# Query-latent RMS norm: how the squares of the two c_q halves are combined, across the tensor, scalar and Pool engines

A Trainium2 kernel in raw Bass, reviewed for correctness before it was run.

## The reference

~~~python
import math
import jax, jax.numpy as jnp
from jax import lax
import numpy as np
D_MODEL = 1024
BATCH = 1
SEQ = 512
DEPTH = 2
BLOCK_Q = 128
EPS = 1e-6
SB_HEADS = 8
SB_HEAD_DIM = 64
MLA_HEADS = 8
MLA_Q_LORA = 256
MLA_KV_LORA = 128
MLA_NOPE = 64
MLA_ROPE = 32
MLA_V = 64
ROPE_THETA = 10000.0
DSA_HEADS = 8
DSA_HEAD_DIM = 64
IDX_HEADS = 8
IDX_DIM = 32
TOPK_MAX = 256
REL_BUCKETS = 32
REL_MAX_DIST = 128
N_BRANCH = 3
BRANCH_WIDTH = 512
IN_SIZES = (SB_HEADS * SB_HEAD_DIM, SB_HEADS * SB_HEAD_DIM, SB_HEADS * SB_HEAD_DIM,
            MLA_Q_LORA, MLA_KV_LORA, MLA_ROPE,
            DSA_HEADS * DSA_HEAD_DIM, DSA_HEAD_DIM, DSA_HEAD_DIM,
            IDX_HEADS * IDX_DIM, IDX_DIM, IDX_HEADS,
            BRANCH_WIDTH, BRANCH_WIDTH, BRANCH_WIDTH,
            N_BRANCH * D_MODEL)
D_IN = sum(IN_SIZES)
kernel_name = 'hybrid_sb_mla_dsa_gated_block'
def _split_points(sizes):
    pts, acc = [], 0
    for s in sizes[:-1]:
        acc += s
        pts.append(acc)
    return pts
def rms_norm(x, g):
    xf = x.astype(jnp.float32)
    y = xf * lax.rsqrt(jnp.mean(xf * xf, axis=-1, keepdims=True) + EPS)
    return (y * g.astype(jnp.float32)).astype(x.dtype)
def apply_rope(x, cos, sin):
    xf = x.astype(jnp.float32)
    x1, x2 = xf[..., : MLA_ROPE // 2], xf[..., MLA_ROPE // 2:]
    return jnp.concatenate([x1 * cos - x2 * sin, x2 * cos + x1 * sin], axis=-1).astype(x.dtype)
def t5_bucket(dist):
    n = jnp.maximum(dist, 0)
    exact = REL_BUCKETS // 2
    nf = jnp.maximum(n, 1).astype(jnp.float32)
    large = exact + (jnp.log(nf / exact) / math.log(REL_MAX_DIST / exact)
                     * (REL_BUCKETS - exact)).astype(jnp.int32)
    large = jnp.minimum(large, REL_BUCKETS - 1)
    return jnp.where(n < exact, n, large)
def stick_breaking_attention(q, k, v):
    B, S, H, dh = q.shape
    kf, vf = k.astype(jnp.float32), v.astype(jnp.float32)
    key_idx = jnp.arange(S)
    def block(n):
        start = n * BLOCK_Q
        qb = lax.dynamic_slice_in_dim(q, start, BLOCK_Q, axis=1).astype(jnp.float32)
        z = jnp.einsum('bqhd,bkhd->bhqk', qb, kf) * (dh ** -0.5)
        q_idx = start + jnp.arange(BLOCK_Q)
        mask = key_idx[None, :] < q_idx[:, None]
        log_1m = jnp.where(mask, jax.nn.log_sigmoid(-z), 0.0)
        csum = jnp.cumsum(log_1m, axis=-1)
        log_a = jax.nn.log_sigmoid(z) + csum[..., -1:] - csum
        a = jnp.where(mask, jnp.exp(log_a), 0.0)
        return jnp.einsum('bhqk,bkhd->bqhd', a, vf)
    out = lax.map(block, jnp.arange(S // BLOCK_Q))
    return out.transpose(1, 0, 2, 3, 4).reshape(B, S, H * dh).astype(q.dtype)
def causal_softmax_attention(q, k, v, scale):
    B, S, H, _ = q.shape
    dv = v.shape[-1]
    kf, vf = k.astype(jnp.float32), v.astype(jnp.float32)
    key_idx = jnp.arange(S)
    def block(n):
        start = n * BLOCK_Q
        qb = lax.dynamic_slice_in_dim(q, start, BLOCK_Q, axis=1).astype(jnp.float32)
        logits = jnp.einsum('bqhd,bkhd->bhqk', qb, kf) * scale
        q_idx = start + jnp.arange(BLOCK_Q)
        mask = key_idx[None, :] <= q_idx[:, None]
        p = jax.nn.softmax(jnp.where(mask, logits, -jnp.inf), axis=-1)
        return jnp.einsum('bhqk,bkhd->bqhd', p, vf)
    out = lax.map(block, jnp.arange(S // BLOCK_Q))
    return out.transpose(1, 0, 2, 3, 4).reshape(B, S, H * dv).astype(q.dtype)
_gather_rows = jax.vmap(lambda a, i: a[i])
def dsa_attention(q, k, v, ix_q, ix_k, ix_w, positions, rel_bias):
    B, S, H, dh = q.shape
    topk = min(TOPK_MAX, S // 4)
    ixk = ix_k.astype(jnp.float32)
    key_idx = jnp.arange(S)
    def block(n):
        start = n * BLOCK_Q
        q_idx = start + jnp.arange(BLOCK_Q)
        iq = lax.dynamic_slice_in_dim(ix_q, start, BLOCK_Q, axis=1).astype(jnp.float32)
        iw = lax.dynamic_slice_in_dim(ix_w, start, BLOCK_Q, axis=1).astype(jnp.float32)
        s_idx = jax.nn.relu(jnp.einsum('bqhd,bkd->bqhk', iq, ixk) * (IDX_DIM ** -0.5))
        score = jnp.einsum('bqh,bqhk->bqk', iw * (IDX_HEADS ** -0.5), s_idx)
        score = jnp.where(key_idx[None, None, :] <= q_idx[None, :, None], score, -jnp.inf)
        _, sel = lax.top_k(score, topk)
        valid = sel <= q_idx[None, :, None]
        kg = _gather_rows(k, sel).astype(jnp.float32)
        vg = _gather_rows(v, sel).astype(jnp.float32)
        qb = lax.dynamic_slice_in_dim(q, start, BLOCK_Q, axis=1).astype(jnp.float32)
        logits = jnp.einsum('bqhd,bqkd->bqhk', qb, kg) * (dh ** -0.5)
        pq = lax.dynamic_slice_in_dim(positions, start, BLOCK_Q, axis=1)
        pk = _gather_rows(positions, sel)
        bias = rel_bias.astype(jnp.float32)[t5_bucket(pq[:, :, None] - pk)]
        logits = logits + jnp.moveaxis(bias, -1, 2)
        p = jax.nn.softmax(jnp.where(valid[:, :, None, :], logits, -jnp.inf), axis=-1)
        return jnp.einsum('bqhk,bqkd->bqhd', p, vg)
    out = lax.map(block, jnp.arange(S // BLOCK_Q))
    return out.transpose(1, 0, 2, 3, 4).reshape(B, S, H * dh).astype(q.dtype)
def hybrid_layer(x, positions, cos, sin, norm_g, w_in, q_norm_g, kv_norm_g, w_uq, w_ukv,
                 mla_q_g, mla_k_g, dsa_q_g, dsa_k_g, rel_bias, gate_b, w_branch, w_out):
    B, S, D = x.shape
    h = rms_norm(x, norm_g)
    proj = h @ w_in
    (sa_q, sa_k, sa_v, c_q, c_kv, k_pe, ds_q, ds_k, ds_v, ix_q, ix_k, ix_w,
     z_a, z_b, z_c, g) = jnp.split(proj, _split_points(IN_SIZES), axis=-1)
    y_a = stick_breaking_attention(sa_q.reshape(B, S, SB_HEADS, SB_HEAD_DIM),
                                   sa_k.reshape(B, S, SB_HEADS, SB_HEAD_DIM),
                                   sa_v.reshape(B, S, SB_HEADS, SB_HEAD_DIM))
    q_b = (rms_norm(c_q, q_norm_g) @ w_uq).reshape(B, S, MLA_HEADS, MLA_NOPE + MLA_ROPE)
    kv_b = (rms_norm(c_kv, kv_norm_g) @ w_ukv).reshape(B, S, MLA_HEADS, MLA_NOPE + MLA_V)
    k_nope, v_b = kv_b[..., :MLA_NOPE], kv_b[..., MLA_NOPE:]
    k_b = jnp.concatenate([k_nope, jnp.broadcast_to(k_pe[:, :, None, :], (B, S, MLA_HEADS, MLA_ROPE))], axis=-1)
    q_b = rms_norm(q_b, mla_q_g)
    k_b = rms_norm(k_b, mla_k_g)
    c4, s4 = cos[:, :, None, :], sin[:, :, None, :]
    q_b = jnp.concatenate([q_b[..., :MLA_NOPE], apply_rope(q_b[..., MLA_NOPE:], c4, s4)], axis=-1)
    k_b = jnp.concatenate([k_b[..., :MLA_NOPE], apply_rope(k_b[..., MLA_NOPE:], c4, s4)], axis=-1)
    y_b = causal_softmax_attention(q_b, k_b, v_b, (MLA_NOPE + MLA_ROPE) ** -0.5)
    y_c = dsa_attention(rms_norm(ds_q.reshape(B, S, DSA_HEADS, DSA_HEAD_DIM), dsa_q_g),
                        rms_norm(ds_k, dsa_k_g), ds_v,
                        ix_q.reshape(B, S, IDX_HEADS, IDX_DIM), ix_k, ix_w,
                        positions, rel_bias)
    branches = jnp.stack([y_a * jax.nn.silu(z_a), y_b * jax.nn.silu(z_b), y_c * jax.nn.silu(z_c)], axis=2)
    up = jnp.einsum('bsnc,ncd->bsnd', branches, w_branch)
    gates = jax.nn.sigmoid(g.reshape(B, S, N_BRANCH, D) + gate_b)
    merged = jnp.sum(gates * up, axis=2)
    return x + merged @ w_out
def setup_inputs(seed: int = 0) -> dict:
    key = jax.random.key(seed)
    ks = jax.random.split(key, 17)
    f32 = jnp.float32
    def nrm(k, shape, scale):
        return jax.random.normal(k, shape, f32) * scale
    def gain(k, shape):
        return 1.0 + 0.02 * jax.random.normal(k, shape, f32)
    x = jax.random.normal(ks[0], (BATCH, SEQ, D_MODEL), f32)
    offset = jax.random.randint(ks[1], (BATCH, 1), 0, 1024, dtype=jnp.int32)
    positions = offset + jnp.arange(SEQ, dtype=jnp.int32)[None, :]
    return {
        'x': x,
        'positions': positions,
        'norm_g': gain(ks[2], (DEPTH, D_MODEL)),
        'w_in': nrm(ks[3], (DEPTH, D_MODEL, D_IN), D_MODEL ** -0.5),
        'mla_q_norm_g': gain(ks[4], (DEPTH, MLA_Q_LORA)),
        'mla_kv_norm_g': gain(ks[5], (DEPTH, MLA_KV_LORA)),
        'mla_w_uq': nrm(ks[6], (DEPTH, MLA_Q_LORA, MLA_HEADS * (MLA_NOPE + MLA_ROPE)), MLA_Q_LORA ** -0.5),
        'mla_w_ukv': nrm(ks[7], (DEPTH, MLA_KV_LORA, MLA_HEADS * (MLA_NOPE + MLA_V)), MLA_KV_LORA ** -0.5),
        'mla_q_g': gain(ks[8], (DEPTH, MLA_NOPE + MLA_ROPE)),
        'mla_k_g': gain(ks[9], (DEPTH, MLA_NOPE + MLA_ROPE)),
        'dsa_q_g': gain(ks[10], (DEPTH, DSA_HEAD_DIM)),
        'dsa_k_g': gain(ks[11], (DEPTH, DSA_HEAD_DIM)),
        'rel_bias': nrm(ks[12], (REL_BUCKETS, DSA_HEADS), 0.5),
        'gate_b': nrm(ks[13], (DEPTH, N_BRANCH, D_MODEL), 0.02),
        'w_branch': nrm(ks[14], (DEPTH, N_BRANCH, BRANCH_WIDTH, D_MODEL), BRANCH_WIDTH ** -0.5),
        'w_out': nrm(ks[15], (DEPTH, D_MODEL, D_MODEL), D_MODEL ** -0.5),
    }
def reference(x, positions, norm_g, w_in, mla_q_norm_g, mla_kv_norm_g, mla_w_uq, mla_w_ukv,
              mla_q_g, mla_k_g, dsa_q_g, dsa_k_g, rel_bias, gate_b, w_branch, w_out):
    half = MLA_ROPE // 2
    inv_freq = ROPE_THETA ** (-(jnp.arange(half, dtype=jnp.float32) * 2.0) / MLA_ROPE)
    ang = positions.astype(jnp.float32)[..., None] * inv_freq
    cos, sin = jnp.cos(ang), jnp.sin(ang)
    for l in range(DEPTH):
        x = hybrid_layer(x, positions, cos, sin, norm_g[l], w_in[l], mla_q_norm_g[l], mla_kv_norm_g[l],
                         mla_w_uq[l], mla_w_ukv[l], mla_q_g[l], mla_k_g[l], dsa_q_g[l], dsa_k_g[l],
                         rel_bias, gate_b[l], w_branch[l], w_out[l])
    return x
_drawn_inputs = setup_inputs
def setup_inputs(seed=0):
    import zlib
    import numpy as np
    out = dict(_drawn_inputs(seed))
    spreads = {}
    factors = {'norm_g': 3.956,
     'mla_q_norm_g': 8.0,
     'mla_kv_norm_g': 8.0,
     'mla_q_g': 8.0,
     'mla_k_g': 8.0,
     'dsa_q_g': 8.0,
     'dsa_k_g': 8.0,
     'gate_b': 8.0}
    for name, (base, spread) in spreads.items():
        noise = np.random.default_rng([zlib.crc32(name.encode()), seed]).standard_normal(out[name].shape)
        drawn = base * np.exp(spread * noise) if base else spread * noise
        out[name] = __import__('jax').numpy.asarray(drawn.astype(out[name].dtype))
    for name, factor in factors.items():
        out[name] = (out[name] * factor).astype(out[name].dtype)
    return out
~~~

## The kernel before

This version passed the check below.

Parts that the change does not touch are left out, as marked.

~~~python
from contextlib import ExitStack
import math
import numpy as np
import concourse.bass as bass
from concourse import mybir
ALU = mybir.AluOpType
ACT = mybir.ActivationFunctionType
F32 = mybir.dt.float32
F32R = mybir.dt.float32r
BF16 = mybir.dt.bfloat16
I32 = mybir.dt.int32
AX_X = mybir.AxisListType.X
P = 128
D = 1024
S = 512
DEPTH = 2
KT = D // P
ST = S // P
HEADS = 8
HD = 64
NOPE, ROPE = 64, 32
QK = NOPE + ROPE
Q_LORA, KV_LORA = 256, 128
IDX_DIM = 32
TOPK = min(256, S // 4)
BUCKETS, MAX_DIST = 32, 128
BW = 512
EPS = 1e-6
THETA = 10000.0
SIZES = dict(sa_q=512, sa_k=512, sa_v=512, c_q=Q_LORA, c_kv=KV_LORA, k_pe=ROPE, ds_q=512, ds_k=HD,
             ds_v=HD, ix_q=HEADS * IDX_DIM, ix_k=IDX_DIM, ix_w=HEADS, z=3 * BW, g=3 * D)
COL = {}
# ... lines 33 to 36 left out
SLAB = 2 * P
SMALL = P
MASKED = -1e30
TAKEN = -3e38
CLIP = 30.0
STICK_SCALE = HD ** -0.5
OFF = [P * (t * (t + 1) // 2) for t in range(ST)]
SOFF = [P * (t * ST - t * (t - 1) // 2) for t in range(ST)]
STRIPS = P * ST * (ST + 1) // 2
# ... lines 46 to 52 left out
def constants():
# ... lines 54 to 69 left out
    cols[:, 0] = np.tile(bucket_thresholds(), P // BUCKETS)
    cols[64:, 1] = np.tile(inv, 4)
# ... lines 72 to 75 left out
N_MATS = 6
# ... lines 77 to 85 left out
SLABS = slab_plan()
NS = len(SLABS)
SLAB_NO = {n: i for i, n in enumerate(SLABS)}
RAW, RING = 2, 2
INDEX_UNITS = [(h, t) for h in range(HEADS) for t in range(1, ST)]
N_STICK = HEADS * ST
N_SOFT = 2 * HEADS * ST
S_RING, T_RING = 2, 2
T_LAG, AV_LAG = 3, 5
DVE_SLABS = SLABS[1:]
PR, ODD = 4, 3
N_MLA = N_SOFT // 2
DSA_STEPS = N_MLA // 2
DSA_T, DSA_AV, DSA_RING = 2, 3, 8
HI_Z = {1: ("z0_0", 0, 1), 7: ("z0_1", 0), 9: ("z0_1", 1)}
LO_Z = {2: ("z0_0", 0), 3: ("z0_0", 1), 8: ("z0_1", 0), 10: ("z0_1", 1)}
FILL_Z = {5: (0, 1), 7: (1, 3), 9: (3, 5), 11: (5, 6), 13: (6, 7), 15: (7, 8)}
FILL = ["c_kv", "sa_q2", "ds_k", "sa_q3", "sa_k2", "ds_q0", "sa_k3", "ds_q1", "c_q0", "c_q1", "ds_q2", "ds_q3"]
NORMED = [t for t in FILL if not t.startswith("sa")]
STEPS = N_STICK // 2
HALF_AT = {}
for _k in range(2 * len(FILL)):
    HALF_AT[2 * (_k // 3) + _k % 3 // 2, "abb"[_k % 3]] = (FILL[_k // 2], _k % 2)
DONE = {at: tile for at, (tile, part) in HALF_AT.items() if part}
NORM_AT = {at[0] + 1: tile for at, tile in DONE.items() if tile in NORMED}
EARLY = [tile for at, tile in DONE.items() if at[1] == "a" and tile in NORMED]
SPLIT_AT = {4: "sa_k1", 5: "ds_q0", 9: "c_q", 11: "ds_q1", 14: "uq", 16: "ukv"}
CQ_SPLIT = 14
SEQ = (2, 3, 0, 1)
BIAS_OUT = 4
GROUPS = S // 16
REACH_RING = 12
G_AT = {"k_pe": (0, 4), "ix_q0": (4, 8), "ix_q1": (8, 11), "sa_q0a": (11, 14), "sa_q0b": (14, 17), "sa_q1a": (17, 20),
        "sa_q1b": (20, 23), "sa_k0a": (23, 26), "sa_k0b": (26, 29), "sa_k1a": (29, 32)}
N_GAINS = 8
K_RING = 4
# ... lines 122 to 139 left out
def build(nc, x, positions, norm_g, w_in, q_norm_g, kv_norm_g, w_uq, w_ukv, mla_q_g, mla_k_g,
# ... lines 141 to 144 left out
    with ctx:
        def signal(name):
            signals[name] = Signal(ctx.enter_context(nc.semaphore(name)), name, known, layer)
# ... lines 148 to 150 left out
        ctx.enter_context(nc.sbuf_tensor("arena", [P, arena_bytes // 4], F32))
# ... lines 152 to 218 left out
        LAST_NORM = FILL[-1]
# ... lines 220 to 273 left out
        bank = [ctx.enter_context(nc.psum_tensor(f"bank{i}", [P, S], F32)) for i in range(8)]
        NORM, Y = 6, 7
# ... lines 276 to 353 left out
        TILE = {t: i for i, t in enumerate(dense_tiles)}
        FIRST_GATE = TILE["z0_1"]
        GATE_RING = (FIRST_GATE % 2, 1 - FIRST_GATE % 2, 4, 5)
# ... lines 357 to 651 left out
        WEIGHTS = 4
# ... lines 653 to 667 left out
        def _(pe):
# ... lines 669 to 675 left out
            def bias_groups(a, b):
                for G in range(a, b):
# ... lines 678 to 684 left out
                    for g in range(4 * G, 4 * G + 4):
                        r = slice(32 * (g % 4), 32 * (g % 4) + 32)
                        pe.wait_ge(*(reach_pool if on_pool(g) else reach_ready).of(0, g))
                        if g == 0:
                            pe.wait_ge(*pool_work.of(0, "step 2"))
                        for part in range(3):
                            mm = pe.matmul(bank[i][r, 0:w], step_b[:, part, :], reach_tile(g)[:, 0:w], start=part == 0,
# ... lines 692 to 706 left out
            for layer.l in range(DEPTH):
# ... lines 708 to 712 left out
                def tile_bank(tile):
# ... lines 714 to 721 left out
                    return dbank(tile)
                def three(out_ap, terms, start=True, stop=True):
                    n = len(terms)
                    for i, (lh, ll, rh, rl) in enumerate(terms):
# ... lines 726 to 772 left out
                def index_scores(group):
                    for u in range(4 * group, 4 * group + 4):
# ... lines 775 to 780 left out
                        pe.matmul(ix_bank(u)[:, 0:P * (t + 1)], ix_q[:, h, t * P:(t + 1) * P],
                                  ix_k[:, 0:P * (t + 1)], start=True, stop=True).then_inc(*ix_mm.tick(u))
                if layer.l == 0:
                    use("sa_q0")
# ... lines 785 to 850 left out
                for part in ("sa_q", "sa_k", "ds_q"):
                    for j in range(4):
                        place_of[f"{part}{j}"] = (f"{part}{j // 2}", (j % 2) * P)
                def norm(tile, weights, src, start=True, stop=True, k=P):
                    b = bank[3 if tile == LAST_NORM else NORM]
                    mm = pe.matmul(b[:, :], weights[0:k, :], src[0:k, :], start=start, stop=stop)
                    mm.then_inc(*norm_sum.tick(tile))
                def z_of(p):
                    for u, o, pair, kt, w in stick_units(p):
# ... lines 860 to 867 left out
                        pe.matmul(bank[2 + u % 4][:, 0:w], sa_k[r, pair, kt * P:(kt + 1) * P], sa_q[r, pair, kt * P:S],
                                  start=True, stop=True).then_inc(*stick_z.tick(u))
                def suffix_of(p):
                    for u, o, pair, kt, w in stick_units(p):
# ... lines 872 to 881 left out
                    for u, o, pair, kt, w in stick_units(p):
# ... lines 883 to 885 left out
                        pe.matmul(bank[2 + u % 4][:, 0:w], suffix, lo_strip(o, kt, w), start=False,
                                  stop=True, skip_group_check=True).then_inc(*stick_sum.tick(u))
                def pv_of(p):
                    for u, o, pair, kt, w in stick_units(p):
# ... lines 890 to 894 left out
                        pe.matmul(bank[Y][HD * o:HD * o + HD, kt * P:S], sa_v[:, kt, h * HD:(h + 1) * HD],
                                  stick_a[:, o, 0:w], start=kt == ST - 1, stop=kt == 0,
                                  skip_group_check=True).then_inc(*pv_done.tick("stick", u))
                def fill(i, slot):
                    if (i, slot) in HALF_AT:
# ... lines 900 to 905 left out
                            mm.then_inc(*dense.tick(tile))
                uq = [w[:, SLAB_NO["uq"] % RING, 0:16 * P].rearrange("p (c h n) -> p c h n", c=2, h=HEADS) for w in (w_hi, w_lo)]
                ukv = [w[:, SLAB_NO["ukv"] % RING, 0:HEADS * P] for w in (w_hi, w_lo)]
                def values_b(s):
                    b = t_bank(s)
                    q = slice(s * P, (s + 1) * P)
                    if s >= T_RING:
                        pe.wait_ge(*act_evac.at(f"v_b{s - T_RING}"))
                    else:
                        pe.wait_ge(*stick_prob.at(N_STICK - 1))
                    three(b[:, :], [(ckv_hi[:, q], ckv_lo[:, q], ukv[0][:, HEADS * NOPE:], ukv[1][:, HEADS * NOPE:])]
                          ).then_inc(*dense.tick(f"v_b{s}"))
                def prep_q(h):
                    if h == 0:
                        use("uq")
                        pe.wait_ge(*dve_evac.at("c_q1lo"))
                    b = tile_bank(f"qh{h}")
                    three(b[:, :], [(uq[0][:, c, h, :], uq[1][:, c, h, :], cq_hi[:, c, :], cq_lo[:, c, :]) for c in range(2)]
                          ).then_inc(*dense.tick(f"qh{h}"))
                def prep_k(p):
                    if p == 0:
                        use("ukv")
                    b = tile_bank(f"kp{p}")
                    two = slice(2 * p * NOPE, (2 * p + 2) * NOPE)
                    three(b[:, :], [(ukv[0][:, two], ukv[1][:, two], ckv_hi[:, :], ckv_lo[:, :])]
                          ).then_inc(*dense.tick(f"kp{p}"))
                def norm_q(h):
                    pe.wait_ge(*act_evac.at(f"qh{h}sq"))
                    if h >= 2:
                        pe.wait_ge(*act_evac.at(f"qh{h - 1}ln" if h % 2 else f"kp{h // 2}ln"))
                    norm(f"qh{h}", first_qk, q_sq if h else soft[0])
                def norm_k(p):
                    pe.wait_ge(*pool_work.at(f"kp{p}sq"))
                    pe.wait_ge(*act_evac.at(f"qh{2 * p - 1 if p else 0}ln"))
                    norm(f"kp{p}", per_head, kp_sq)
                def norm_tile(tile):
                    k = NORMED.index(tile)
                    if tile == "ds_q0":
                        pe.wait_ge(*dve_evac.at("ds_v"))
                    elif tile == LAST_NORM:
                        pe.wait_ge(*stick_prob.at(N_STICK - 3))
                    elif k and tile != "c_q1":
                        pe.wait_ge(*act_evac.at(NORMED[k - 1] + "ln"))
                    pe.wait_ge(*act_evac.at(tile + "sq"))
                    if tile == "c_q0":
                        norm(tile, ones, norm_sq, True, False)
                    elif tile == "c_q1":
                        norm(tile, ones, norm_sq, False, True)
                    elif tile == "ds_k":
                        norm(tile, ones, norm_sq, k=HD)
                    else:
                        norm(tile, ones if tile == "c_kv" else per_head, norm_sq)
                for i in range(STEPS + 2):
                    if i < STEPS:
                        z_of(i)
                    if i == STEPS:
                        prep_q(0)
                    if i >= 2:
                        pv_of(i - 2)
                    if i == STEPS + 1:
                        values_b(0)
                        norm_k(0)
                    if NORM_AT.get(i) in EARLY:
                        norm_tile(NORM_AT[i])
                    fill(i, "a")
                    if 1 <= i <= STEPS:
                        suffix_of(i - 1)
                    if NORM_AT.get(i - 1) == "ds_k":
                        pe.wait_ge(*act_evac.at("ds_kln"))
                        pe.wait_ge(*dve_evac.at("ds_k"))
                        r = slice(HD, P)
                        for s in range(ST):
                            mm = pe.transpose(bank[NORM][:, s * HD:(s + 1) * HD], norm_out[r, s * P:(s + 1) * P], eye[r, r])
                        mm.then_inc(*norm_sum.tick("ds_v"))
                    if i == STEPS:
                        pe.wait_ge(*act_evac.at(NORMED[-2] + "ln"))
                        norm_q(0)
                        prep_k(0)
                    if i in NORM_AT and NORM_AT[i] not in EARLY:
                        norm_tile(NORM_AT[i])
                    fill(i, "b")
                    if i == STEPS + 1:
                        values_b(1)
                        prep_q(1)
                def s_of(u):
                    br, h, t = soft_units[u]
                    b, w = s_bank(u), P * (t + 1)
                    q = slice(t * P, (t + 1) * P)
# ... lines 994 to 1003 left out
                    if br == "mla":
                        if u == 1:
                            pe.wait_ge(*dve_evac.at("kh1"))
                        if t == 0:
                            pe.wait_ge(*q_made(h).at(f"qh{h}rope"))
                            pe.wait_ge(*pool_work.at(f"kh{h}rope"))
                            pe.wait_ge(*dve_evac.at(f"kh{h}"))
                        pe.matmul(b[:, 0:w], q_head[:, h % 2, q], k_head[:, h % K_RING, 0:w], start=True, stop=True
                                  ).then_inc(*logits.tick(u))
                    else:
                        if h == 0 and t == 0:
                            pe.wait_ge(*dve_evac.at("ds_q3"))
                        r = slice(HD * (h % 2), HD * (h % 2) + HD)
                        pe.matmul(b[:, 0:w], ds_q[r, h // 2, q], ds_k[r, 0:w], start=True, stop=True).then_inc(*logits.tick(u))
                def t_of(u):
                    br, h, t = soft_units[u]
# ... lines 1020 to 1078 left out
                def first_z(a, b):
                    if a == 0:
                        use("z0_0")
                        pe.wait_ge(*act_evac.at(f"qh{HEADS - 1}ln"))
                    mm = three(dbank("z0_0")[:, :], [(hslab("z0_0", k, 0, P), hslab("z0_0", k, 0, P, False),
                                                     h_hi[:, k, :], h_lo[:, k, :]) for k in range(a, b)],
# ... lines 1085 to 1164 left out
        def _(e):
            layer.l = 0
            def stats_of(s):
                sq, ln, rs = (stat[:, i + s:i + s + 1] for i in (0, 4, 8))
                e.wait_ge(*(x_new.before(1, s) if layer.l else x_in[s].at()))
                e.activation(x_sq[:, :], x_sb[:, s, :], ACT.Square, accum_out=sq).then_inc(*x_stat.tick("sq", s))
                e.wait_ge(*x_stat.at("sq", s))
                e.activation(ln, sq, ACT.Ln, bias=stat[:, 60:61], scale=1.0 / D).then_inc(*x_stat.tick("ln", s))
                e.wait_ge(*x_stat.at("ln", s))
                e.activation(rs, ln, ACT.Exp, scale=-0.5).then_inc(*x_stat.tick("rs", s))
            def h_hi_of(s):
                for j in range(2):
# ... lines 1177 to 1198 left out
            for layer.l in range(DEPTH):
# ... lines 1200 to 1202 left out
                e.wait_ge(*dense.at("k_pe"))
                e.activation(k_pe_sq[0:32, :], dbank("k_pe")[64:96, :], ACT.Square).then_inc(*act_evac.tick("k_pe low"))
                e.activation(k_pe_sq[64:96, :], dbank("k_pe")[64:96, :], ACT.Square).then_inc(*act_evac.tick("k_pe"))
                if layer.l == 0:
                    e.copy(k_rope[64:P, :], dbank("k_pe")[64:P, :]).then_inc(*act_evac.tick("k_pe raw"))
                    bias_copies(0, 2)
                hi(2)
                def copy_sa(part, j):
                    e.wait_ge(*dense.at(f"{part}{j}"))
                    dst = sa_q if part == "sa_q" else sa_k
                    e.copy(dst[:, j, :], dbank(f"{part}{j}")[:, :]).then_inc(*act_evac.tick(f"{part}{j}"))
                def index_relus(group, first=0, last=4):
                    for u in range(4 * group + first, 4 * group + last):
# ... lines 1216 to 1275 left out
                hi(7)
                def rs_of(tile, n, dst, scale=1.0):
                    e.wait_ge(*norm_sum.at(tile))
                    e.activation(dst, bank[3 if tile == LAST_NORM else NORM][:, :], ACT.Ln, bias=stat[:, 60:61], scale=1.0 / n
                                 ).then_inc(*act_evac.tick(tile + "ln"))
                    e.wait_ge(*act_evac.at(tile + "ln"))
                    b = 0.0 if scale == 1.0 else stat[:, 61:62] if scale == HD ** -0.5 else stat[:, 62:63]
                    e.activation(dst, dst, ACT.Exp, scale=-0.5, bias=b).then_inc(*act_evac.tick(tile + "rs"))
                def sq_q(h):
                    e.wait_ge(*dense.at(f"qh{h}"))
# ... lines 1286 to 1290 left out
                    e.activation(q_sq[:, :] if h else soft[0], dbank(f"qh{h}")[:, :], ACT.Square
                                 ).then_inc(*act_evac.tick(f"qh{h}sq"))
                def sq_k(p):
                    e.wait_ge(*dense.at(f"kp{p}"))
                    if p:
                        e.wait_ge(*norm_sum.at(f"kp{p - 1}"))
                    e.activation(kp_sq[:, :], dbank(f"kp{p}")[:, :], ACT.Square).then_inc(*act_evac.tick(f"kp{p}sq"))
                def rs_q(h):
                    if h:
                        e.wait_ge(*q_made(h - 1).at(f"qh{h - 1}rope"))
                    rs_of(f"qh{h}", QK, q_rs[:, :], QK ** -0.5)
                def rs_k(p):
                    if p == 0:
                        e.wait_ge(*dve_evac.at(NORMED[-2]))
                    else:
                        e.wait_ge(*dve_evac.at(f"kh{2 * p - 1}"))
                        e.wait_ge(*pool_work.at(f"kh{2 * p - 1}rope"))
                    rs_of(f"kp{p}", QK, k_rs[:, :])
                def softplus(p):
                    for u, o, pair, kt, w in stick_units(p):
                        v = soft[u % 4][:, 0:w]
                        e.wait_ge(*stick_clip.at(u))
                        e.activation(v, v, ACT.Exp).then_inc(*stick_exp.tick("exp", u))
                        e.wait_ge(*stick_exp.at("exp", u))
                        e.activation(v, v, ACT.Ln, bias=1.0).then_inc(*stick_exp.tick("ln", u))
                def rounded(p, head=None):
                    for u, o, pair, kt, w in stick_units(p):
                        if head not in (None, o):
                            continue
                        e.wait_ge(*sp_masked.at(u))
                        if kt == ST - 1 and pair:
                            e.wait_ge(*stick_sum.at(2 * p - 1))
                        e.copy(sp_hi[:, o, SOFF[kt]:SOFF[kt] + w], soft[u % 4][:, 0:w]).then_inc(*sp_rounded.tick(u))
                def stick_probs(p, head=None):
                    for u, o, pair, kt, w in stick_units(p):
                        if head not in (None, o):
                            continue
                        e.wait_ge(*stick_sum.at(u))
                        if p:
                            e.wait_ge(*pv_done.at("stick", u - 2))
                        e.activation(stick_a[:, o, 0:w], bank[2 + u % 4][:, 0:w], ACT.Exp, scale=STICK_SCALE
                                     ).then_inc(*stick_prob.tick(u))
                def tile_done(tile):
                    if tile is None:
                        return
                    if tile not in NORMED:
                        copy_sa(tile[:-1], int(tile[-1]))
                        return
                    if tile == "ds_q2":
                        e.wait_ge(*dve_evac.at("c_q1lo"))
                    e.wait_ge(*dense.at(tile))
                    k = NORMED.index(tile)
                    if k:
                        e.wait_ge(*norm_sum.at(NORMED[k - 1]))
                    r = slice(0, HD if tile == "ds_k" else P)
                    e.activation(norm_sq[r, :], dbank(tile)[r, :], ACT.Square).then_inc(*act_evac.tick(tile + "sq"))
                    if tile == "c_q0":
                        e.copy(cq_out[0][:, :], dbank(tile)[:, :]).then_inc(*act_evac.tick(tile))
                def split_part(i, part):
                    if i in SPLIT_AT:
                        split_hi(e, SPLIT_AT[i], part)
                def norm_scale(tile):
                    if tile == "c_q0":
                        return
                    k = NORMED.index(tile)
                    if tile == LAST_NORM:
                        rs_of(tile, HD, soft[1], HD ** -0.5)
                        return
                    if k:
                        prev = NORMED[k - 1] if NORMED[k - 1] != "c_q0" else NORMED[k - 2]
                        e.wait_ge(*dve_evac.at(prev))
                    n = {"c_kv": KV_LORA, "c_q1": Q_LORA}.get(tile, HD)
                    rs_of(tile, n, norm_rs[:, :], HD ** -0.5 if tile.startswith("ds_q") else 1.0)
                for i in range(STEPS):
                    tile_done(DONE.get((i - 1, "b")))
                    if i == CQ_SPLIT:
                        for c in range(2):
                            e.wait_ge(*dve_evac.at(f"c_q{c}"))
                            e.copy(cq_hi[:, c, :], cq_out[c][:, :]).then_inc(*act_evac.tick(f"cq_hi{c}"))
                    if i % ST == 1:
                        stick_probs(i - 1)
                    if i == STEPS - 1:
                        norm_scale(NORM_AT[i])
                    softplus(i)
                    split_part(i, 0)
                    early = i % ST == 2
                    if early:
                        for head in range(2):
                            stick_probs(i - 1, head)
                            rounded(i, head)
                    tile_done(DONE.get((i, "a")))
                    if NORM_AT.get(i) in EARLY and i < STEPS - 1:
# ... lines 1383 to 1390 left out
                    if i == 2:
                        e.wait_ge(*dve_evac.at("c_kv"))
                        if layer.l == 0:
                            for slot in range(BIAS_OUT):
# ... lines 1395 to 1468 left out
                for n in range(3):
                    for m in range(4):
                        e.wait_ge(*dense.at(f"z{n}_{m}"))
                        if 4 * n + m >= 2:
                            pn, pm = divmod(4 * n + m - 2, 4)
                            e.wait_ge(*branch.at(f"z{pn}_{pm}z"))
                        e.activation(z_sig[:, m % 2, :], dbank(f"z{n}_{m}")[:, :], ACT.Sigmoid).then_inc(*gate_sig.tick("z", n, m))
                        if m % 2:
                            hi(nxt)
# ... lines 1478 to 1518 left out
        def _(e):
            layer.l = 0
            def xn_of(s):
                stats, mine = x_stat, dve_stat
                sq, r0, v, t, r = (stat[:, i + s:i + s + 1] for i in (0, 8, 24, 28, 12))
                e.wait_ge(*stats.at("rs", s))
                e.tensor_scalar(v, sq, 1.0 / D, EPS, ALU.mult, ALU.add).then_inc(*mine.tick("rms v", s))
                e.tensor_tensor(t, r0, r0, ALU.mult).then_inc(*mine.tick("rms t0", s))
                e.wait_ge(*mine.at("rms t0", s))
                e.tensor_tensor(t, t, v, ALU.mult).then_inc(*mine.tick("rms t1", s))
                e.wait_ge(*mine.at("rms t1", s))
                e.tensor_scalar(t, t, -0.5, 1.5, ALU.mult, ALU.add).then_inc(*mine.tick("rms t2", s))
                e.wait_ge(*mine.at("rms t2", s))
                e.tensor_tensor(r, r0, t, ALU.mult).then_inc(*mine.tick("rms r", s))
# ... lines 1533 to 1536 left out
            def h_lo_of(s):
                for j in range(2):
                    e.wait_ge(*h_hi_done.at(s, j))
                    cols = (slice(None), slice(4 * j, 4 * j + 4), slice(s * P, (s + 1) * P))
                    e.tensor_tensor(h_lo[cols], turn_bank(s, j)[:, :].rearrange("p (k q) -> p k q", k=4),
                                    h_hi[cols].bitcast(F32), ALU.subtract).then_inc(*h_lo_done.tick(s, j))
            e.memset(ones_line[:, :], 1.0).then_inc(*setup_dve.tick("ones line"))
            e.memset(step_f[:, :], 0.0).then_inc(*setup_dve.tick("z0"))
            e.memset(prev_f[:, :], 0.0).then_inc(*setup_dve.tick("steps_zero"))
# ... lines 1546 to 1576 left out
            for layer.l in range(DEPTH):
                gain = gains[:, layer.l, :]
                def ix_q_parts(j):
                    e.wait_ge(*dense.at(f"ix_q{j}"))
                    e.tensor_copy(ix_q_hi[:, j, :], dbank(f"ix_q{j}")[:, :]).then_inc(*dve_evac.tick(f"ix_q{j}hi"))
                    e.wait_ge(*dve_evac.at(f"ix_q{j}hi"))
                    e.tensor_tensor(ix_q_lo[:, j, :], dbank(f"ix_q{j}")[:, :], ix_q_hi[:, j, :].bitcast(F32), ALU.subtract
                                    ).then_inc(*dve_evac.tick(f"ix_q{j}"))
                def first_rope_products():
                    rows, low_rows = slice(64, 96), slice(96, P)
                    e.wait_ge(*cos_done.at("sin"))
                    e.wait_ge(*gains_in.at("b", DEPTH - 1, 2))
                    e.memset(cos_sin[0:64, :], 1.0).then_inc(*setup_dve.tick("cs ones"))
                    e.tensor_scalar(gains[:, :, 6:7], gains[:, :, 6:7], -1.0, None, ALU.mult).then_inc(*setup_dve.tick("less"))
                    e.tensor_scalar(cos_sin[64:P, :], ang[64:P, :], sign[64:P, :], None, ALU.mult).then_inc(*setup_dve.tick("cs"))
# ... lines 1592 to 1596 left out
                def first_rope_sums():
                    rows, low_rows = slice(64, 96), slice(96, P)
                    e.wait_ge(*dve_evac.at("kr0"))
                    e.tensor_tensor(k_rope[low_rows, :], k_rope[rows, :], turns[rows, :], ALU.add).then_inc(*dve_evac.tick("kr1"))
                    e.tensor_tensor(k_rope[rows, :], k_rope[rows, :], turns[rows, :], ALU.add).then_inc(*dve_evac.tick("kr"))
                    e.wait_ge(*dve_evac.at("kr"))
# ... lines 1603 to 1796 left out
                if layer.l == 0:
                    e.wait_ge(*setup_dve.at("cs ones"))
                    e.wait_ge(*setup_dve.at("cs"))
                e.wait_ge(*dve_evac.at("c_q1lo"))
# ... lines 1801 to 1825 left out
                for i in range(N_MLA):
# ... lines 1827 to 1836 left out
                    e.tensor_tensor_reduce(out=probs[:, i % PR, 0:w], in0=s_bank(i)[:, 0:w], in1=later[:, S - w:S], scale=1.0,
                                           scalar=-TAKEN, op0=ALU.add, op1=ALU.min, accum_out=least).then_inc(*row_max.tick(i))
                    if i:
                        inverse(i - 1)
# ... lines 1841 to 1863 left out
                for j in range(DSA_STEPS):
                    for u, o, h, t in dsa_units(j):
# ... lines 1866 to 1871 left out
                        e.tensor_tensor_reduce(out=probs[:, u % PR, 0:w], in0=s_bank(u)[:, 0:w],
                                               in1=bias[:, o, OFF[t]:OFF[t] + w], scale=1.0, scalar=-TAKEN,
                                               op0=ALU.add, op1=ALU.min, accum_out=least).then_inc(*row_max.tick(u))
                    mask_bias(e, j + 2, 1)
                    for i in (N_MLA + 2 * j, N_MLA + 2 * j + 1):
# ... lines 1877 to 1884 left out
                for n in range(3):
                    for m in range(4):
# ... lines 1887 to 1889 left out
                        yt = (y[:, 4 * n + m, :] if n < 2 else y_dsa[:, m, :])
                        e.tensor_tensor(zs, zs, dbank(tile)[:, :], ALU.mult).then_inc(*branch.tick(tile + "z"))
                        e.wait_ge(*branch.at(tile + "z"))
                        if n == 0 and m == 0:
# ... lines 1894 to 1903 left out
                    for half in range(2):
                        split_lo(e, SLABS[nxt])
                        nxt += 1
                        for m in range(4 * half, 4 * half + 4):
# ... lines 1908 to 1915 left out
                            else:
                                g = gate[:, m % 4, :]
                                e.tensor_tensor(g, g, b[:, :], ALU.mult).then_inc(*up_gated.tick(ups))
                                e.wait_ge(*up_gated.at(ups))
                                e.tensor_tensor(merged[:, m, :], merged[:, m, :], g, ALU.add).then_inc(*merge.tick("sum", ups))
                            ups += 1
                        if nxt < NS:
# ... lines 1923 to 1932 left out
                for c in range(2):
                    if c == 1:
                        split_lo(e, SLABS[NS - 1])
                    for s in SEQ:
                        a = 0
                        if (layer.l, c, s) == (DEPTH - 1, 1, SEQ[-1]):
                            a = S // 2
                            e.wait_ge(*out_mm.at("left half"))
                            xs = x_sb[:, s, S:S + a]
                            e.tensor_tensor(xs, xs, bank[2 + s][:, 0:a], ALU.add).then_inc(*x_new.tick("left half"))
                        e.wait_ge(*out_mm.at(c, 1, s))
                        xs = x_sb[:, s, c * S + a:(c + 1) * S]
                        e.tensor_tensor(xs, xs, out_bank(c, s, a)[:, a:S], ALU.add).then_inc(*x_new.tick(c, s))
                        if c == 1 and layer.l < DEPTH - 1:
                            layer.l += 1
# ... lines 1948 to 1963 left out
        def _(e):
            layer.l = 0
            hi_rows = slice(64, P)
            def angles(e):
# ... lines 1968 to 1986 left out
                step("t1")
                e.tensor_scalar(turns[hi_rows, :], turns[hi_rows, :], magic, 1.0, ALU.add, ALU.mult).then_inc(*angle_step.tick("t2"))
                step("t2")
                e.tensor_scalar(turns[hi_rows, :], turns[hi_rows, :], magic, 1.0, ALU.subtract, ALU.mult).then_inc(*angle_step.tick("t3"))
                step("t3")
                for i, c in enumerate((c1, c2, c3)):
# ... lines 1993 to 1997 left out
                    e.wait_ge(*angle_step.at("r", i))
                e.tensor_scalar(ang[hi_rows, :], ang[hi_rows, :], phase[hi_rows, :], 1.0, ALU.add, ALU.mult).then_inc(*angle_step.tick("r3"))
                step("r3")
                e.tensor_scalar(turns[hi_rows, :], ang[hi_rows, :], 3.1415925, -3.1415925, ALU.min, ALU.max
                                ).then_inc(*angle_step.tick("angle"))
                step("angle")
            split_lo(e, SLABS[0])
            layer.l = 0
            e.wait_ge(*setup_dve.at("steps"))
            for part in range(3):
                e.tensor_copy(step_b[:, part, :], step_f[:, :]).then_inc(*pool_work.tick(f"step {part}"))
                if part < 2:
                    e.wait_ge(*pool_work.at(f"step {part}"))
                    e.tensor_tensor(step_f[:, :], step_f[:, :], step_b[:, part, :], ALU.subtract
                                    ).then_inc(*pool_work.tick(f"step rest {part}"))
                    e.wait_ge(*pool_work.at(f"step rest {part}"))
            e.wait_ge(*setup_dve.at("edge", 3))
            reaches(e, 0, GROUPS, pool=True)
            angles(e)
            for layer.l in range(DEPTH):
                def lo(s):
                    split_lo(e, SLABS[s])
                n_ix = 3 * HEADS
                for t in range(1, ST):
                    e.wait_ge(*score_sum.at(n_ix - 4 + t))
                    d = score[:, OFF[t] + P * t:OFF[t] + P * (t + 1)]
                    e.affine_select(out=d, in_=d, pattern=[[-1, P]], compare_op=ALU.is_ge, fill=MASKED, base=0,
                                    channel_multiplier=1).then_inc(*score_masked.tick(t))
                def mask_probs(p):
                    for u, o, pair, kt, w in stick_units(p):
                        d = stick_a[:, o, 0:P]
                        e.wait_ge(*stick_prob.at(u))
                        e.affine_select(out=d, in_=d, pattern=[[1, P]], compare_op=ALU.is_gt, fill=0.0, base=0,
                                        channel_multiplier=-1).then_inc(*prob_masked.tick(u))
                def sum_lo(p):
                    for u, o, pair, kt, w in stick_units(p):
                        own, later = lo_strip(o, kt, w)[:, P:w], lo_strip(o, kt + 1, w - P)
                        e.wait_ge(*stick_sum.at(u))
                        e.tensor_tensor(own, own.bitcast(F32), later.bitcast(F32), ALU.add).then_inc(*lo_summed.tick(u))
                        e.wait_ge(*lo_summed.at(u))
                for i in range(STEPS + 1):
                    if i % ST == 1:
                        mask_probs(i - 1)
                    if i < STEPS:
                        for u, o, pair, kt, w in stick_units(i):
                            d = soft[u % 4][:, 0:P]
                            e.wait_ge(*stick_sp.at(u))
                            e.affine_select(out=d, in_=d, pattern=[[1, P]], compare_op=ALU.is_gt, fill=0.0, base=0,
                                            channel_multiplier=-1).then_inc(*sp_masked.tick(u))
                    if i and i % ST != 1:
                        mask_probs(i - 1)
                    if i % ST in (2, 3):
                        sum_lo(i - 1)
                    if i == 2:
                        e.wait_ge(*act_evac.at("ckv_hi"))
                        e.tensor_tensor(ckv_lo[:, :], norm_out[:, :], ckv_hi[:, :].bitcast(F32), ALU.subtract
                                        ).then_inc(*pool_work.tick("ckv_lo"))
                def rope_k(h):
                    r = slice(0, 64) if h % 2 == 0 else slice(64, P)
                    e.wait_ge(*act_evac.at(f"kp{h // 2}rs"))
                    if h >= K_RING:
                        e.wait_ge(*logits.at(4 * (h - K_RING) + 3))
                    e.tensor_tensor(k_head[64:P, h % K_RING, :], k_rope[r, :], k_rs[r, :], ALU.mult
                                    ).then_inc(*pool_work.tick(f"kh{h}rope"))
                    e.wait_ge(*pool_work.at(f"kh{h}rope"))
                def squares_k(p):
                    e.wait_ge(*act_evac.at(f"kp{p}sq"))
                    e.tensor_tensor(kp_sq[:, :], kp_sq[:, :], k_pe_sq[:, :], ALU.add).then_inc(*pool_work.tick(f"kp{p}sq"))
                    e.wait_ge(*pool_work.at(f"kp{p}sq"))
                e.wait_ge(*prob_masked.at(N_STICK - 1))
                squares_k(0)
                rope_k(0)
                rope_k(1)
                for i in range(N_SOFT + 1):
                    if i:
                        u = i - 1
                        w = P * (soft_units[u][2] + 1)
                        e.wait_ge(*row_inv.at(u))
# ... lines 2076 to 2081 left out
                    if i < N_SOFT:
                        br, h, t = soft_units[i]
                        if br == "mla" and 0 < h < HEADS - 1 and t == 0:
                            e.wait_ge(*dve_evac.at(f"qh{h + 1}"))
                            e.wait_ge(*act_evac.at(f"qh{h + 1}rs"))
                            q = q_head[:, (h + 1) % 2, :]
                            e.tensor_tensor(q, q, q_rs[:, :], ALU.mult).then_inc(*pool_work.tick(f"qh{h + 1}rope"))
                        if br == "mla" and h + 2 < HEADS and h % 2 == 0 and t == 0:
                            if i:
# ... lines 2091 to 2100 left out
_INS = ["x", "positions", "norm_g", "w_in", "mla_q_norm_g", "mla_kv_norm_g", "mla_w_uq", "mla_w_ukv",
        "mla_q_g", "mla_k_g", "dsa_q_g", "dsa_k_g", "rel_bias", "gate_b", "w_branch", "w_out"]
def program(nc, arrays, known):
    args = [nc.dram_tensor(n, a.shape, mybir.dt.from_np(a.dtype), kind="ExternalInput").ap() for n, a in arrays.items()]
    out = nc.dram_tensor("out_dram", (1, S, D), F32, kind="ExternalOutput").ap()
    bias_dram = nc.dram_tensor("bias_dram", (HEADS, S, S), F32).ap()
# ... lines 2107 to 2118 left out
~~~

## The change

The RMS norm of the 256-wide query latent used two accumulating ones-matmuls, one for each 128-row half. This version squares the second half into `norm_rs`, which is idle at that point, and lets the Pool engine add it to the first half's squares in `norm_sq`. The tensor engine then needs a single ones-matmul for both halves. The scalar engine also no longer waits for the first half's matmul before it squares the second.

~~~diff
--- before.py
+++ after.py
@@ -938,24 +938,25 @@
                     pe.wait_ge(*pool_work.at(f"kp{p}sq"))
                     pe.wait_ge(*act_evac.at(f"qh{2 * p - 1 if p else 0}ln"))
                     norm(f"kp{p}", per_head, kp_sq)
                 def norm_tile(tile):
+                    if tile == "c_q0":
+                        return
                     k = NORMED.index(tile)
                     if tile == "ds_q0":
                         pe.wait_ge(*dve_evac.at("ds_v"))
                     elif tile == LAST_NORM:
                         pe.wait_ge(*stick_prob.at(N_STICK - 3))
-                    elif k and tile != "c_q1":
-                        pe.wait_ge(*act_evac.at(NORMED[k - 1] + "ln"))
-                    pe.wait_ge(*act_evac.at(tile + "sq"))
-                    if tile == "c_q0":
-                        norm(tile, ones, norm_sq, True, False)
-                    elif tile == "c_q1":
-                        norm(tile, ones, norm_sq, False, True)
-                    elif tile == "ds_k":
+                    elif k:
+                        pe.wait_ge(*act_evac.at(NORMED[k - (2 if tile == "c_q1" else 1)] + "ln"))
+                    if tile == "c_q1":
+                        pe.wait_ge(*pool_work.at("c_q squares"))
+                    else:
+                        pe.wait_ge(*act_evac.at(tile + "sq"))
+                    if tile == "ds_k":
                         norm(tile, ones, norm_sq, k=HD)
                     else:
-                        norm(tile, ones if tile == "c_kv" else per_head, norm_sq)
+                        norm(tile, ones if tile in ("c_kv", "c_q1") else per_head, norm_sq)
                 for i in range(STEPS + 2):
                     if i < STEPS:
                         z_of(i)
                     if i == STEPS:
@@ -1339,12 +1340,15 @@
                     if tile == "ds_q2":
                         e.wait_ge(*dve_evac.at("c_q1lo"))
                     e.wait_ge(*dense.at(tile))
                     k = NORMED.index(tile)
-                    if k:
+                    if tile == "c_q1":
+                        e.wait_ge(*dve_evac.at("ds_q1"))
+                    elif k:
                         e.wait_ge(*norm_sum.at(NORMED[k - 1]))
                     r = slice(0, HD if tile == "ds_k" else P)
-                    e.activation(norm_sq[r, :], dbank(tile)[r, :], ACT.Square).then_inc(*act_evac.tick(tile + "sq"))
+                    dst = norm_rs if tile == "c_q1" else norm_sq
+                    e.activation(dst[r, :], dbank(tile)[r, :], ACT.Square).then_inc(*act_evac.tick(tile + "sq"))
                     if tile == "c_q0":
                         e.copy(cq_out[0][:, :], dbank(tile)[:, :]).then_inc(*act_evac.tick(tile))
                 def split_part(i, part):
                     if i in SPLIT_AT:
@@ -2035,8 +2039,11 @@
                         e.wait_ge(*stick_sum.at(u))
                         e.tensor_tensor(own, own.bitcast(F32), later.bitcast(F32), ALU.add).then_inc(*lo_summed.tick(u))
                         e.wait_ge(*lo_summed.at(u))
                 for i in range(STEPS + 1):
+                    if NORM_AT.get(i) == "c_q1":
+                        e.wait_ge(*act_evac.at("c_q1sq"))
+                        e.tensor_tensor(norm_sq[:, :], norm_sq[:, :], norm_rs[:, :], ALU.add).then_inc(*pool_work.tick("c_q squares"))
                     if i % ST == 1:
                         mask_probs(i - 1)
                     if i < STEPS:
                         for u, o, pair, kt, w in stick_units(i):
~~~

## The check

The check is the build for the chip, then a run in the instruction-level simulator with its race detector on. The run must end, and the outputs must be finite and agree with the reference within bounds. The ways it can end:

A. it passes
B. a data race: two accesses to the same memory (SBUF, PSUM or DRAM) that nothing orders, a PSUM bank conflict among them
C. a semaphore race: a wait that different increments can meet, or an increment or clear that is not ordered with a wait and can change what the wait sees
D. deadlock or hang: instructions wait on each other for ever, whether the build finds the cycle, the simulator stops, or the run times out
E. NaN or inf turns up in an output or on the way
F. wrong values: finite, but they differ from the reference by more than the check allows
G. a read of memory that was never written or still holds another tile's data, or an access out of bounds
H. the build refuses the kernel: no space, an operand or instruction that the hardware rules do not allow, or a check of the builder such as low-precision accumulation
I. the chip stops the program with an error

## The review, before the run

**Schedule.** `NORMED` is c_kv, ds_k, ds_q0, ds_q1, c_q0, c_q1, ds_q2, ds_q3. From `HALF_AT`, c_q0 completes at (11, b), c_q1 at (12, b) and ds_q2 at (14, a). `NORM_AT` therefore puts c_q0 at 12 and c_q1 at 13. ACT squares c_q0 at the start of trip 12 and c_q1 at the start of trip 13. The new Pool branch fires once per layer, at i = 13 of `range(STEPS + 1)`.

**`norm_sq`.**
- ACT writes the c_q0 squares after `norm_sum.at("ds_q1")`, so the previous matmul has finished reading.
- Pool waits for `c_q1sq`. That tick follows `c_q0sq` on the same in-order counter, so both inputs are complete.
- PE waits for `pool_work.at("c_q squares")`.
- The next ACT write, for ds_q2, waits for `norm_sum.at("c_q1")`.
- `tile_done("ds_q2")` also waits for `c_q1lo`, which suggests that a `cq_out` half shares one of these scratch buffers. DVE should fill it only after `c_q1rs`, which lies behind Pool and PE through `norm_sum`.

**`norm_rs`, the place that deserves the least trust.**
- It gains a second use inside one norm.
- Its previous reader is the DVE scaling of ds_q1. The new `e.wait_ge(*dve_evac.at("ds_q1"))` is the same guard that `norm_scale("c_q1")` already used.
- Pool reads the squares. The later Ln overwrites them only after `norm_sum.at("c_q1")`, and that matmul waited for Pool. The chain Pool, PE, ACT is closed.

**PSUM bank NORM.** The c_q0 matmul used to carry the wait for `ds_q1ln`. The offset `k - (2 if tile == "c_q1" else 1)` gives 5 − 2 = 3, which is ds_q1, so c_q1 now carries it. The matmul uses the default `start=True, stop=True`, so it clears and overwrites instead of adding to a stale sum. ds_q2 still waits for `c_q1ln`. The other branches of `norm_tile` behave as before.

**Missing tick.** `norm_sum` no longer has a c_q0 tick. The visible wait that would name it is `NORMED[k - 1]` in `tile_done` for c_q1, and it was replaced. ds_q2 looks up c_q1. `norm_scale` already skips c_q0. A hidden wait on that name is unlikely.

**Deadlock.**
- Pool at 13 blocks on ACT's first work of trip 13 before `mask_probs(12)`.
- That ACT work needs `dense` c_q1 from PE `fill(12, "b")`, which follows `suffix_of(11)` and needs only Pool trips up to 12. The early return at PE trip 12 removes a wait there.
- The ds_q1 wait should add nothing new. c_q1 is two tiles after ds_q1 in the dense order, so with alternating dense banks its fill already needs ds_q1 evacuated.
- PE at 13 runs `pv_of(11)` and `suffix_of(12)` first. Their Pool inputs come from trip 12: `mask_probs(11)` and `sp_masked` for step 12.
- ACT reaches `stick_probs(12)` after its squares, so no cycle forms.

**Semaphores.** `pool_work` gains one increment per layer, always from Pool and always between `ckv_lo` and `kp0sq`. Counts come from named ticks, so later waits shift with it. No later Pool instruction in the stick loop touches `norm_sq` or `norm_rs`, so the missing self-wait is harmless.

**Operands and numerics.**
- The add has the same form as the existing `kp_sq` add, without bitcasts. `kp_sq` and `norm_sq` both feed `norm` with `per_head`, so their dtypes should be compatible.
- Both operands are full [P, S] SBUF tiles on the same partitions. Pool touches no PSUM, which the Trainium skill's PSUM page forbids.
- `ones` over the elementwise sum gives the same 256-row total, and `rs_of` still divides by `Q_LORA`. Only rounding order changes.
- `norm` was called with `ones` for both halves before, and the new tuple `("c_kv", "c_q1")` keeps that.

What remains is hidden declarations: the dtypes and aliases of the two scratch tiles.

A 0.90, B 0.03, C 0.01, D 0.02, E 0.005, F 0.015, G 0.005, H 0.01, I 0.005.

Forecast: A

## The result

The version passed the check. It also gave the right result on a Trainium2 chip.

## Why

The change passes because each new hand-over between engines has a wait, and each wait that went away was moved or guarded something that no longer happens. What a slip would have done is reasoned from the code and not run.

**Both squares are finished before the add.** ACT squares c_q0 into `norm_sq` at the head of its trip 12 and c_q1 into `norm_rs` at the head of its trip 13. Pool waits on `act_evac.at("c_q1sq")`. That count includes the earlier `c_q0sq` increment of the same counter, so one wait covers both inputs. Had `dst` stayed `norm_sq` for c_q1, the c_q0 squares would have been lost, because no matmul reads them in between any more.

**The matmul reads the sum, not one half.** PE now waits on `pool_work.at("c_q squares")`. Had it kept `act_evac.at(tile + "sq")`, no printed wait would have ordered its read of `norm_sq` against Pool's in-place write.

**`norm_rs` is free when the squares arrive.** By the guards, its last use is the scaling of ds_q1 on DVE. The new line `e.wait_ge(*dve_evac.at("ds_q1"))` guards this; `norm_scale("c_q1")` had the same guard, but later in ACT's code. Without it, unless a left-out wait gives the same order, the square could overwrite factors that DVE still needs. After the add, ACT's Ln overwrites `norm_rs` only behind `norm_sum.at("c_q1")`. That matmul waited for Pool, so Pool's read comes first.

**`norm_sq` is not refilled early.** ds_q2, the next tile in `NORMED`, is squared behind `norm_sum.at("c_q1")`.

**Bank NORM.** c_q1 is now a single matmul with the default `start=True`. The Trainium skill's page "PSUM — Partial Sum Buffer" states that a matmul with the first flag overwrites and one without it adds where an earlier matmul left the bits set. On a chip, keeping the old `False, True` arguments would therefore have added the ds_q1 sums.

The offset of 2 makes PE wait for `ds_q1ln`. With 1 the name would be `c_q0ln`, which `norm_scale` never ticks because it returns for c_q0. The `ds_q1ln` order probably also follows from the Pool wait: Pool waits for ACT's c_q1 square, and that waits for DVE's ds_q1.

**No printed wait is left on the missing tick.** `norm_sum` no longer has a c_q0 increment. `tile_done("c_q1")` would have waited for it through `NORMED[k - 1]`, and its new branch avoids that.

**No cycle.** In Pool's code the new wait stands at the head of trip 13, before `mask_probs(12)`. In ACT's code the square it needs stands at the head of trip 13, before `stick_probs(12)`. That square needs PE's `fill(12, "b")`. PE's next needs from Pool, judged by the data because the waits themselves are left out, come with `pv_of(11)` and `suffix_of(12)` in its trip 13; they rest on `mask_probs(11)` and on the masking of step 12, both in Pool's trip 12.

**Scratch aliases.** `tile_done("ds_q2")` waits for `c_q1lo`, which hints at shared storage. `cq_out[0]` is unlikely to be either scratch tile: in the earlier passing version the c_q1 squares and then the Ln overwrote both after the copy into `cq_out[0]`.

**Numbers.** `ones` over the elementwise sum gives, up to rounding, the same 256-term total, and `rs_of` still divides by `Q_LORA`.

**Not settled.** The dtypes of the two scratch tiles, the DVE lines that read `norm_rs`, and where `cq_out[1]` lives are not in the printed code. The pass shows that they agree with the change, not which of the waits were indispensable. No run shows a gain in time.

## On a chip

A simulator pass may leave open orderings that matter on silicon; the Trainium skill's "GPSIMD Engine Reference" says consecutive Pool instructions do not order the Q7 cores against each other. By the code, the new add works elementwise on the same partitions and its consumer waits on its semaphore, so this does not bite. The chip result was right, but it says nothing about speed.

## The review in hindsight

The review forecast A and was right. Two steps decided it: "That tick follows `c_q0sq` on the same in-order counter, so both inputs are complete", and for `norm_rs`, "The chain Pool, PE, ACT is closed."

Some steps were thinner than they read. The dtype argument, "`kp_sq` and `norm_sq` both feed `norm` with `per_head`", says nothing about `norm_rs`, which is the new operand of the add and the new target of Square. Its declaration is in lines left out, so the point could only be left open, as the review's closing line on hidden declarations did.

The alias worry went from "suggests" to the argument that DVE should fill the shared half only after `c_q1rs`; that does not cover `cq_out[0]`, which ACT fills earlier. For `cq_out[0]` the earlier version nearly closes it, since both scratch tiles were overwritten after the copy into it.

For the ds_q1 wait, the deadlock paragraph relied on "alternating dense banks", which no printed line states, though the `FIRST_GATE % 2` in `GATE_RING` hints at it. The order of the code carries most of the argument: the ds_q1 norm belongs to trip 11 and the new wait sits in trip 13.

## What to carry to other kernels

When two accumulating matmuls become one matmul over a pre-added operand, follow every tick and wait of the one removed: each guard must move to a wait that still stands, unless what it guarded no longer happens, and nothing may still wait on its tick. Check that the survivor starts its own accumulation group. When an idle buffer is borrowed, find its last reader before the loan and its next writer after it, and trace each to a wait.
